# Feed-forward weight line: forming the low halves of some down-projection weight pieces on GpSimd instead of VectorE

A Trainium2 kernel in Tile, reviewed for correctness before it was run.

## The reference

~~~python
import jax, jax.numpy as jnp
from jax import lax
import numpy as np
D_MODEL = 2048
BATCH = 1
SEQ = 256
DEPTH = 1
HEAD_DIM = 128
N_Q_HEADS = D_MODEL // HEAD_DIM
N_KV_HEADS = N_Q_HEADS // 4
Q_PER_KV = N_Q_HEADS // N_KV_HEADS
ATTN_WIDTH = N_Q_HEADS * HEAD_DIM
KV_WIDTH = N_KV_HEADS * HEAD_DIM
AXIS_ROPE_DIM = HEAD_DIM // 2
ROPE_THETA = 10000.0
Q_BLOCK = 128
FOURIER_GROUPS = 8
FOURIER_GROUP_DIM = 128
FOURIER_WIDTH = FOURIER_GROUPS * FOURIER_GROUP_DIM
N_BRANCHES = 2
IN_WIDTH = ATTN_WIDTH + 2 * KV_WIDTH + FOURIER_WIDTH + N_BRANCHES * D_MODEL
SPLIT_POINTS = [ATTN_WIDTH, ATTN_WIDTH + KV_WIDTH, ATTN_WIDTH + 2 * KV_WIDTH,
                ATTN_WIDTH + 2 * KV_WIDTH + FOURIER_WIDTH]
D_FF = ((8 * D_MODEL // 3 + 255) // 256) * 256
MACARON_WEIGHT = 0.5
GRID_W = 64
EPS = 1e-6
kernel_name = "hybrid_gated_fnet_axial_gqa_macaron"
def _rms_norm(x, g):
    xf = x.astype(jnp.float32)
    y = xf * lax.rsqrt(jnp.mean(xf * xf, axis=-1, keepdims=True) + EPS)
    return (y * g.astype(jnp.float32)).astype(x.dtype)
def _swiglu(x, w_gate, w_up, w_down):
    return (jax.nn.silu(x @ w_gate) * (x @ w_up)) @ w_down
def _macaron_ffn(x, pre_g, w_gate, w_up, w_down, post_g):
    return x + MACARON_WEIGHT * _rms_norm(_swiglu(_rms_norm(x, pre_g), w_gate, w_up, w_down), post_g)
def _axial_rope_tables(seq):
    rows = seq // GRID_W
    row = jnp.repeat(jnp.arange(rows, dtype=jnp.float32), GRID_W)
    col = jnp.tile(jnp.arange(GRID_W, dtype=jnp.float32), rows)
    n_freq = AXIS_ROPE_DIM // 2
    inv_freq = ROPE_THETA ** (-jnp.arange(n_freq, dtype=jnp.float32) / n_freq)
    ang_r = row[:, None] * inv_freq
    ang_c = col[:, None] * inv_freq
    return (jnp.cos(ang_r), jnp.sin(ang_r), jnp.cos(ang_c), jnp.sin(ang_c))
def _rotate(xs, cos, sin):
    x1, x2 = jnp.split(xs.astype(jnp.float32), 2, axis=-1)
    c = cos[None, :, None, :]
    s = sin[None, :, None, :]
    return jnp.concatenate([x1 * c - x2 * s, x2 * c + x1 * s], axis=-1)
def _apply_axial_rope(x, tables):
    cos_r, sin_r, cos_c, sin_c = tables
    x_row, x_col = jnp.split(x, 2, axis=-1)
    return jnp.concatenate([_rotate(x_row, cos_r, sin_r), _rotate(x_col, cos_c, sin_c)], axis=-1).astype(x.dtype)
def _blocked_gqa(q, k, v):
    b, s = q.shape[0], q.shape[1]
    n_blk = s // Q_BLOCK
    qb = q.reshape(b, n_blk, Q_BLOCK, N_KV_HEADS, Q_PER_KV, HEAD_DIM).transpose(1, 0, 2, 3, 4, 5)
    scale = HEAD_DIM ** -0.5
    def attend(q_blk):
        sc = jnp.einsum('bqkgd,bskd->bkgqs', q_blk, k, preferred_element_type=jnp.float32) * scale
        p = jax.nn.softmax(sc, axis=-1)
        return jnp.einsum('bkgqs,bskd->bqkgd', p.astype(v.dtype), v)
    o = lax.map(attend, qb)
    return o.transpose(1, 0, 2, 3, 4, 5).reshape(b, s, ATTN_WIDTH)
def _fourier_mix(f):
    b, s = f.shape[0], f.shape[1]
    fg = f.astype(jnp.float32).reshape(b, s, FOURIER_GROUPS, FOURIER_GROUP_DIM)
    mixed = jnp.real(jnp.fft.fft2(fg, axes=(1, 3), norm='ortho'))
    return mixed.reshape(b, s, FOURIER_WIDTH).astype(f.dtype)
def _gated_mixers(h, pre_g, w_in, b_gate, q_norm_g, k_norm_g, w_attn_o, w_fourier, w_out, post_g, rope):
    b, s, _ = h.shape
    u = _rms_norm(h, pre_g)
    q, k, v, f, g = jnp.split(u @ w_in, SPLIT_POINTS, axis=-1)
    q = _apply_axial_rope(_rms_norm(q.reshape(b, s, N_Q_HEADS, HEAD_DIM), q_norm_g), rope)
    k = _apply_axial_rope(_rms_norm(k.reshape(b, s, N_KV_HEADS, HEAD_DIM), k_norm_g), rope)
    v = v.reshape(b, s, N_KV_HEADS, HEAD_DIM)
    y_attn = _blocked_gqa(q, k, v) @ w_attn_o
    y_four = _fourier_mix(f) @ w_fourier
    gates = jax.nn.sigmoid((g.reshape(b, s, N_BRANCHES, D_MODEL) + b_gate).astype(jnp.float32)).astype(h.dtype)
    merged = gates[:, :, 0] * y_attn + gates[:, :, 1] * y_four
    return h + _rms_norm(merged @ w_out, post_g)
def setup_inputs(seed: int = 0) -> dict:
    key = jax.random.key(seed)
    ks = jax.random.split(key, 21)
    def w(k, shape, fan_in):
        return jax.random.normal(k, shape, jnp.float32) * (fan_in ** -0.5)
    def gain(k, shape):
        return 1.0 + 0.05 * jax.random.normal(k, shape, jnp.float32)
    L = DEPTH
    return {
        "x": jax.random.normal(ks[0], (BATCH, SEQ, D_MODEL), jnp.float32),
        "ffn1_pre_g": gain(ks[1], (L, D_MODEL)),
        "ffn1_w_gate": w(ks[2], (L, D_MODEL, D_FF), D_MODEL),
        "ffn1_w_up": w(ks[3], (L, D_MODEL, D_FF), D_MODEL),
        "ffn1_w_down": w(ks[4], (L, D_FF, D_MODEL), D_FF),
        "ffn1_post_g": gain(ks[5], (L, D_MODEL)),
        "mix_pre_g": gain(ks[6], (L, D_MODEL)),
        "w_in": w(ks[7], (L, D_MODEL, IN_WIDTH), D_MODEL),
        "b_gate": 0.1 * jax.random.normal(ks[8], (L, N_BRANCHES, D_MODEL), jnp.float32),
        "q_norm_g": gain(ks[9], (L, HEAD_DIM)),
        "k_norm_g": gain(ks[10], (L, HEAD_DIM)),
        "w_attn_o": w(ks[11], (L, ATTN_WIDTH, D_MODEL), ATTN_WIDTH),
        "w_fourier": w(ks[12], (L, FOURIER_WIDTH, D_MODEL), FOURIER_WIDTH),
        "w_out": w(ks[13], (L, D_MODEL, D_MODEL), D_MODEL),
        "mix_post_g": gain(ks[14], (L, D_MODEL)),
        "ffn2_pre_g": gain(ks[15], (L, D_MODEL)),
        "ffn2_w_gate": w(ks[16], (L, D_MODEL, D_FF), D_MODEL),
        "ffn2_w_up": w(ks[17], (L, D_MODEL, D_FF), D_MODEL),
        "ffn2_w_down": w(ks[18], (L, D_FF, D_MODEL), D_FF),
        "ffn2_post_g": gain(ks[19], (L, D_MODEL)),
    }
def reference(x, ffn1_pre_g, ffn1_w_gate, ffn1_w_up, ffn1_w_down, ffn1_post_g,
              mix_pre_g, w_in, b_gate, q_norm_g, k_norm_g, w_attn_o, w_fourier, w_out, mix_post_g,
              ffn2_pre_g, ffn2_w_gate, ffn2_w_up, ffn2_w_down, ffn2_post_g):
    rope = _axial_rope_tables(x.shape[1])
    h = x
    for l in range(DEPTH):
        h = _macaron_ffn(h, ffn1_pre_g[l], ffn1_w_gate[l], ffn1_w_up[l], ffn1_w_down[l], ffn1_post_g[l])
        h = _gated_mixers(h, mix_pre_g[l], w_in[l], b_gate[l], q_norm_g[l], k_norm_g[l],
                          w_attn_o[l], w_fourier[l], w_out[l], mix_post_g[l], rope)
        h = _macaron_ffn(h, ffn2_pre_g[l], ffn2_w_gate[l], ffn2_w_up[l], ffn2_w_down[l], ffn2_post_g[l])
    return h
_drawn_inputs = setup_inputs
def setup_inputs(seed=0):
    import zlib
    import numpy as np
    out = dict(_drawn_inputs(seed))
    spreads = {}
    factors = {'q_norm_g': 8.0, 'k_norm_g': 8.0, 'ffn2_post_g': 3.685}
    for name, (base, spread) in spreads.items():
        noise = np.random.default_rng([zlib.crc32(name.encode()), seed]).standard_normal(out[name].shape)
        drawn = base * np.exp(spread * noise) if base else spread * noise
        out[name] = __import__('jax').numpy.asarray(drawn.astype(out[name].dtype))
    for name, factor in factors.items():
        out[name] = (out[name] * factor).astype(out[name].dtype)
    return out
~~~

## The kernel before

This version passed the check below.

Parts that the change does not touch are left out, as marked.

~~~python
import math
from contextlib import ExitStack
import numpy as np
import concourse.bass as bass
import concourse.tile as tile
from concourse import mybir
from concourse._compat import with_exitstack
F32 = mybir.dt.float32
F32R = mybir.dt.float32r
BF16 = mybir.dt.bfloat16
I32 = mybir.dt.int32
AF = mybir.ActivationFunctionType
ALU = mybir.AluOpType
AX = mybir.AxisListType
P = 128
D = 2048
S = 256
NT = S // P
KD = D // P
F = 5632
NB = 512
CK = 4
CW = CK * NB
HD = 128
NH = 16
NKV = 4
GROUPS = 8
GH = GROUPS // 2
HW = 64
OW = GH * (HW - 1)
PO = 2 * (HW - 1)
NS = 2 * GH
EW = OW + NS
NYR = 72
EPS = 1e-6
QSCALE = HD ** -0.5
WP = 2
RAW_BUFS = 5
RING = 6
RING_B8 = 2
RAW_B8 = (0, 2, 4, 6)
SPARE = (None, None, "chunk", "u")
SPARE_NEXT = ("b8", None, None, None)
B8 = 12
PLAIN = 2
BY_SEVEN = (0, 1, 2, 4, 5, 6)
CH = 3
WARM = 8
F_AHEAD = 4
ONTO = 2
@with_exitstack
def encoder_layer(
    ctx: ExitStack,
    tc: tile.TileContext,
    x, xgT,
    f1_gate, f1_up, f1_gu, f1_down, f1_post,
    mix_pre, w_in, w_f, b_gate, q_g, k_g, w_ao, w_fo, w_fn, w_out, mix_post,
    f2_pre, f2_gate, f2_up, f2_gu, f2_down, f2_post,
    rope_cos, rope_sin, dft_pos, dft_ch, dft_ones, dft_mid, ident_in,
    out,
):
    nc = tc.nc
    pool = lambda name, bufs, **k: ctx.enter_context(tc.tile_pool(name=name, bufs=bufs, **k))
    const = pool("const", 1)
    wraw = pool("wraw", RAW_BUFS)
    wring = pool("wring", RING)
    b8 = pool("b8", B8)
    chunk = pool("chunk", CH)
    wk = pool("wk", 8)
    xpool = pool("xpool", 3)
    sm = pool("sm", 8)
    pmm = pool("pmm", 5, space=bass.MemoryType.PSUM)
    ptr = pool("ptr", 3, space=bass.MemoryType.PSUM)
    V, A, T = nc.vector, nc.scalar, nc.tensor
    def load(dst, src):
        nc.sync.dma_start(dst, src)
    def big(name, dt=F32, shape=None):
        return b8.tile(shape or [P, D], dt, tag="b8", name=name)
    def work(name, shape=None):
        return wk.tile(shape or [P, NB], F32, tag="wk", name=name)
    def workr(name, shape=None):
        return wk.tile(shape or [P, NB], F32R, tag="wk", name=name)
    def small(name, n):
        if n < 4:
            return sm.tile([P, n], F32, tag="sm" + str(n), name=name)
        return sm.tile([P, 5], F32, tag="sm5", name=name)[:, 0:n]
    latest = {}
    def split(hi, lo, src):
        a = A.activation(hi, src, AF.Copy)
        v = V.tensor_tensor(out=lo, in0=src, in1=hi.bitcast(F32), op=ALU.subtract)
        latest["A"], latest["V"] = a.ins, v.ins
    def mm3(ps, lh, ll, rh, rl, first, last, onto=False):
        T.matmul(ps, lh, rh, start=first, stop=False, skip_group_check=onto)
        T.matmul(ps, lh, rl, start=False, stop=False, skip_group_check=onto)
        return T.matmul(ps, ll, rh, start=False, stop=last, skip_group_check=onto)
    ident = const.tile([P, P], F32, name="ident")
    def piece(src, k0, n, pools=None):
        shape, part = [P, WP, NB], slice(0, n)
        raw = wraw.tile(shape, F32, tag="raw", name="raw")[:, part, :]
        load(raw, src.rearrange("p (k c) -> p k c", k=CK)[:, k0:k0 + n, :])
        pl, th, tl = pools or (wring, "hi", "lo")
        hi = pl.tile(shape, F32R, tag=th, name="whi")[:, part, :]
        lo = pl.tile(shape, F32R, tag=tl, name="wlo")[:, part, :]
        split(hi, lo, raw)
        return [(hi[:, k, :], lo[:, k, :]) for k in range(n)]
    def pieces(src, spare=None):
        whole = {}
        def part(k0):
            if spare in (None, "chunk"):
                return piece(src, k0, WP, (chunk, "ch_hi", "ch_lo") if spare else None)
            if not whole:
                for c in ("h", "l"):
                    shape = [P, CK, NB]
                    whole[c] = big("w" + c, F32R, shape)
            raw = wraw.tile([P, WP, NB], F32, tag="raw", name="raw")
            load(raw[:], src.rearrange("p (k c) -> p k c", k=CK)[:, k0:k0 + WP, :])
            hi, lo = (whole[c][:, k0:k0 + WP, :] for c in "hl")
            split(hi, lo, raw[:])
            return [(hi[:, j, :], lo[:, j, :]) for j in range(WP)]
        return [lambda k0=k0: part(k0) for k0 in range(0, CK, WP)]
    def weights(src, spare=None):
        return [t for load_part in pieces(src, spare) for t in load_part()]
    def rsqrt_steps(ssq, n, inv, name, mult=1.0, pre=None):
        up = (8.0 / 3.0 / mult) ** 2
        a, y, t, w, q, z, t2, w2, r = (small(name + c, n) for c in "aytwqzuvr")
        i = sm.tile([P, n], I32, tag="smi" + str(n), name=name + "i")
        if pre is None:
            yield r, V.tensor_scalar(out=a[:], in0=ssq, scalar1=inv * up, scalar2=EPS * up, op0=ALU.mult, op1=ALU.add)
        else:
            yield r, V.scalar_tensor_tensor(out=a[:], in0=ssq, scalar=inv * up, in1=pre, op0=ALU.mult, op1=ALU.add)
        yield r, V.tensor_scalar(out=i[:], in0=a[:].bitcast(I32), scalar1=1, scalar2=None, op0=ALU.logical_shift_right)
# ... lines 132 to 145 left out
    def transpose4(src, hi_dst, lo_dst):
        pt = ptr.tile([P, 4, P], F32, tag="tr", name="pt")
        for j in range(4):
            T.transpose(pt[:, j, :], src[:, j * P:(j + 1) * P], ident[:])
        split(hi_dst, lo_dst, pt[:])
    def new_chunk(name):
        return (chunk.tile([P, 4, S], F32R, tag="ch_hi", name=name + "h"),
                chunk.tile([P, 4, S], F32R, tag="ch_lo", name=name + "l"))
    def new_u(t):
        return tuple(big(f"u{c}{t}", F32R, [P, KD, P]) for c in "hl")
    def col_block(u, w, nb, between=(), at=()):
        at = list(at)
        ps = [pmm.tile([P, NB], F32, tag="mm", name="pc") for _ in range(NT)]
        step = KD / (len(between) + 1)
        done = 0
        for kg in range(KD // CK):
            wt = weights(w[nb, kg])
            for k in range(CK):
                kk = kg * CK + k
                while at and kk >= at[0][0]:
                    with tc.issue_after(mm.ins):
                        at.pop(0)[1]()
                if done < len(between) and kk >= (done + 1) * step:
                    if between[done]:
                        with tc.issue_after(mm.ins):
                            between[done]()
                    done += 1
# ... lines 173 to 175 left out
    def row_part(ch, wt, t, cb, y, first=False, part=slice(0, NB), onto=False):
        ps = pmm.tile([P, NB], F32, tag="mm", name="pr")[:, part]
        ts = slice(t * P, (t + 1) * P)
        dst = cbs(y[t], cb)[:, part]
        if onto:
            A.activation(ps, dst, AF.Copy)
        for k in range(CK):
            mm = mm3(ps, ch[0][:, k, ts], ch[1][:, k, ts], *(w[:, part] for w in wt[k]), not onto and k == 0, k == CK - 1, onto)
        if onto:
            return mm, ps
        if first:
            A.activation(dst, ps, AF.Copy)
        else:
            V.tensor_tensor(out=dst, in0=ps, in1=dst, op=ALU.add)
        return mm
    def row_block(ch, w, rb, y, first, between=(), inside={}):
        for cb in range(D // NB):
            wt = weights(w[rb, cb])
            if cb < len(between) and between[cb]:
                with tc.issue_after(mm.ins):
                    between[cb]()
            for t in range(NT):
                if (cb, t) in inside:
                    with tc.issue_after(mm.ins):
                        inside[cb, t]()
                mm = row_part(ch, wt, t, cb, y, first)
    def row_blocks(chs, w, rb, y, between=()):
        for cb in range(D // NB):
            if cb < len(between) and between[cb]:
                with tc.issue_after(mm.ins):
                    between[cb]()
            ps = [pmm.tile([P, NB], F32, tag="mm", name="pr") for _ in range(NT)]
            for i, ch in enumerate(chs):
                wt = weights(w[rb + i, cb])
                for t in range(NT):
                    ts = slice(t * P, (t + 1) * P)
                    for k in range(CK):
                        mm = mm3(ps[t][:], ch[0][:, k, ts], ch[1][:, k, ts], *wt[k],
                                 i == 0 and k == 0, i == len(chs) - 1 and k == CK - 1)
            for t in range(NT):
                A.activation(cbs(y[t], cb), ps[t][:], AF.Copy)
    def last_rows(ch, w, rb, y, norm, nxt=None, w_next=None):
        ws = [weights(w[rb, cb], spare=SPARE[cb]) for cb in range(D // NB)]
        def row(t, cb):
            mm, ps = row_part(ch, ws[cb], t, cb, y, onto=True)
            norm.block(t, cb, ps)
            return mm
        if nxt is None:
            for t in range(NT):
                for i, (lo, n) in enumerate(norm.parts):
                    cb, part = lo // NB, slice(lo % NB, lo % NB + n)
                    _, ps = row_part(ch, ws[cb], t, cb, y, part=part, onto=True)
                    norm.block(t, i, ps)
                norm.sums(t)
                norm.scale(t)
                for i in range(len(norm.parts)):
# ... lines 232 to 235 left out
        for cb in range(D // NB):
            row(0, cb)
        norm.sums(0)
        def give(t, *bs):
            for b in bs:
# ... lines 241 to 243 left out
        def turn_behind(mm, t, *bs):
            with tc.issue_after(mm.ins):
                for b in bs:
                    nxt.turn(t, b)
        ps = [pmm.tile([P, NB], F32, tag="mm", name="pc") for _ in range(NT)]
        def col(t, kg):
            for k in range(kg * CK, kg * CK + CK):
                hi, lo = wn[k // WP][k % WP]
                mm = mm3(ps[t][:], nxt.u[t][0][:, k, :], nxt.u[t][1][:, k, :], hi, lo, k == 0, k == KD - 1)
            return mm
        def more(kg, i):
            wn.append(parts[kg][i]())
        with tc.manual_schedule(engines={mybir.EngineType.DVE}):
            more(1, 0)
            norm.scale(0)
# ... lines 259 to 269 left out
            more(2, 0)
            norm.sums(1)
            nxt.squares(0)
            def in_chain():
# ... lines 274 to 277 left out
                turn_behind(mm, 0, 3)
            norm.scale(1, beside=in_chain())
            col(0, 1)
            more(3, 0)
# ... lines 282 to 300 left out
    class PostNorm:
        def __init__(self, y, h, g_post, half, store=None):
            self.y, self.h, self.g, self.half, self.store = y, h, g_post, half, store
            ends = [0, 512, 1024, 1536, 1792, D] if store else range(0, D + 1, NB)
            self.parts = [(a, b - a) for a, b in zip(ends, ends[1:])]
            self.ssq = [small(f"ssq{t}", len(self.parts)) for t in range(NT)]
# ... lines 307 to 310 left out
        def block(self, t, i, ps):
# ... lines 312 to 314 left out
            if self.store:
                A.activation(y, ps, AF.Copy)
                nc.gpsimd.tensor_tensor(out=y, in0=y, in1=self.part(self.g, i), op=ALU.mult)
                return
            m = V.tensor_tensor(out=y, in0=ps, in1=self.part(self.g, i), op=ALU.mult)
            tc.add_manual_dep(m.ins, sq.ins.name, mybir.DependencyInfo(mybir.DependencyClass.Sync, mybir.DependencyReason.DATA),
                              reason="one reader of a PSUM bank at a time")
        def sums(self, t):
            up = (8.0 / 3.0 / self.half) ** 2
            tot = small("tot", 1)
            V.tensor_reduce(out=tot[:], in_=self.ssq[t][:, 0:len(self.parts) - 1], axis=AX.X, op=ALU.add)
            self.pre[t] = small("pre", 1)
            V.tensor_scalar(out=self.pre[t][:], in0=tot[:], scalar1=up / D, scalar2=EPS * up, op0=ALU.mult, op1=ALU.add)
        def scale(self, t, beside=()):
            beside = iter(beside)
            last = self.ssq[t][:, len(self.parts) - 1:len(self.parts)]
            for self.c[t], _ in rsqrt_steps(last, 1, 1.0 / D, "c", self.half, pre=self.pre[t][:]):
                next(beside, None)
            for _ in beside:
                pass
        def add(self, t, i):
# ... lines 336 to 340 left out
    class NextInput:
# ... lines 342 to 346 left out
        def turn(self, t, b):
            if t not in self.u:
                self.u[t] = new_u(t)
            bs = slice(4 * b, 4 * b + 4)
# ... lines 351 to 365 left out
    class Forms:
# ... lines 367 to 369 left out
        def put(self, src):
            out, n = [], src.shape[1]
            while len(out) < n:
                if self.used == self.size:
# ... lines 374 to 376 left out
                    else:
                        rest = xpool.tile([P, 4, P], F32R, tag="xt", name="frest")
                        self.rooms, self.used, self.size = [rest[:, 0:2, :], rest[:, 2:4, :]], 0, 2
                a = len(out)
                m = min(n - a, self.size - self.used)
                hi, lo = (r[:, self.used:self.used + m, :] for r in self.rooms)
                split(hi, lo, src[:, a:a + m, :])
                out += [(hi[:, i, :], lo[:, i, :]) for i in range(m)]
                self.used += m
            return out
        def rows(self):
            pt = ptr.tile([P, NT, P], F32, tag="tr", name="pt")
# ... lines 389 to 392 left out
            self.r = work("r", [P, S])
            A.activation(self.r[:], pt[:].rearrange("p t c -> p (t c)"), AF.Copy)
        def chunk(self, kg):
            ks = slice(kg * CK, (kg + 1) * CK)
            a = chunk.tile([P, CK, S], F32, tag="ch_hi", name="un")
            for t in range(NT):
                V.tensor_tensor(out=a[:, :, t * P:(t + 1) * P], in0=self.u[t][0][:, ks, :].bitcast(F32),
                                in1=self.u[t][1][:, ks, :].bitcast(F32), op=ALU.add)
            V.tensor_tensor(out=a[:], in0=a[:], in1=self.r[:].unsqueeze(1).to_broadcast([P, CK, S]), op=ALU.mult)
            for q in range(CK // 2):
                pair = kg * CK // 2 + q
                if pair in BY_SEVEN:
                    f = chunk.tile([P, 7, P], F32, tag="ch_lo", name="sf")
                    k0, k1 = 2 * q, 2 * q + 1
                    a11, a12, a21, a22 = a[:, k0, 0:P], a[:, k1, 0:P], a[:, k0, P:S], a[:, k1, P:S]
                    A.activation(f[:, 0:2, :], a[:, k0:k1 + 1, 0:P], AF.Copy)
                    A.activation(f[:, 2, :], a22, AF.Copy, scale=-1.0)
                    V.tensor_tensor(out=f[:, 3, :], in0=a21, in1=a22, op=ALU.add)
                    V.tensor_tensor(out=f[:, 4, :], in0=f[:, 3, :], in1=a11, op=ALU.subtract)
                    V.tensor_tensor(out=f[:, 5, :], in0=a11, in1=a21, op=ALU.subtract)
                    V.tensor_tensor(out=f[:, 6, :], in0=a12, in1=f[:, 4, :], op=ALU.subtract)
                    self.seven[pair] = self.put(f[:])
                else:
                    four = self.put(a[:, 2 * q:2 * q + 2, :].rearrange("p k (t c) -> p (k t) c", t=NT))
                    for i in range(2):
                        self.plain[2 * pair + i] = four[NT * i:NT * i + NT]
    turn = {"n": 0, "more": False}
    def ring(src):
        n = src.shape[1]
        i = turn["n"] = (turn["n"] + 1) % (RING + RING_B8)
        if turn["more"] and i % 4 == 1:
            both = big("w2", F32R, [P, 2, WP, NB])
            hi, lo = both[:, 0], both[:, 1]
        else:
            hi = wring.tile([P, WP, NB], F32R, tag="hi", name="whi")
            lo = wring.tile([P, WP, NB], F32R, tag="lo", name="wlo")
        split(hi[:, 0:n, :], lo[:, 0:n, :], src)
        return [(hi[:, i, :], lo[:, i, :]) for i in range(n)]
    def raw_piece(src, i):
        raw = wraw.tile([P, WP, NB], F32, tag="raw", name="raw")
        load(raw[:], src.rearrange("p (i k c) -> p i k c", k=WP, c=NB)[:, i])
        return raw
    class Line:
        def __init__(self):
            self.queue, self.held = [], False
        def feed(self, ready, use, *then, hold=False):
            while len(self.queue) >= RING + RING_B8 * turn["more"]:
                self.next()
            self.queue.append([ready, use, then, hold])
            if not self.held:
                self.prepare()
        def prepare(self):
            for step in self.queue:
                if step[0]:
                    weights, step[0] = step[0](), None
                    step[1] = lambda use=step[1], weights=weights: use(weights)
        def next(self):
            if self.queue[0][0]:
                self.prepare()
            _, use, then, self.held = self.queue.pop(0)
            use()
            for work_ in then:
                work_()
        def end(self):
            while self.queue:
                self.next()
    def swiglu(line, forms, w, hs):
        ps, begun, x = {}, set(), {}
        def mul(n, a, b, last=False):
            if n not in ps:
                ps[n] = ptr.tile([P, NB], F32, tag="tr", name="pc") if n in ("p5", "p7", "p1") else                     pmm.tile([P, NB], F32, tag="mm", name="pc")
            mm3(ps[n][:], *a, *b, n not in begun, last)
            begun.add(n)
        def raw(pair, i):
            return raw_piece(w[pair // 2], pair % 2 * 2 + i)
        def plain(pair, i, *then, hold=False):
            def use(b):
                for t in range(NT):
                    for j in range(2):
                        k = 2 * pair + j
                        mul("gu"[i] + str(t), forms.plain[k][t], b[j], k == KD - 1)
            line.feed(lambda: ring(raw(pair, i)[:]), use, *then, hold=hold)
        def minus(out, a, b):
            V.tensor_tensor(out=out, in0=a, in1=b, op=ALU.subtract)
        def add(out, a, b):
            if out not in x:
                x[out] = work(out)
            V.tensor_tensor(out=x[out][:], in0=ps[a][:], in1=x[b][:], op=ALU.add)
        def copy():
            x["x1"] = work("x1")
            A.activation(x["x1"][:], ps["p1"][:], AF.Copy)
        def silu(t):
            g = x["x" + "13"[t]]
            A.activation(g[:], g[:], AF.Silu)
        def times(t):
            g, up = x["x" + "13"[t]], x["x" + "25"[t]]
            V.tensor_tensor(out=up[:], in0=up[:], in1=g[:], op=ALU.mult)
            hs.append(up)
        def seven(pair, between=None, *then):
            a11, a12, na22, s1, s2, s3, s4 = forms.seven[pair]
            end = pair == BY_SEVEN[-1]
            h = {}
            def first():
                t = chunk.tile([P, WP, NB], F32, tag=("ch_hi", "ch_lo")[BY_SEVEN.index(pair) % 2], name="t13")
                if turn["more"] and pair in RAW_B8:
                    four = big("raw4", F32, [P, 2 * WP, NB])
                    load(four[:], w[pair // 2].rearrange("p (i k c) -> p i k c", i=2, c=NB)[:, pair % 2])
                    ra, rb = four[:, 0:WP, :], four[:, WP:, :]
                    minus(t[:], four[:, 1:3, :], ra)
                else:
                    ra, rb = raw(pair, 0), raw(pair, 1)
                    minus(t[:, 0, :], ra[:, 1, :], ra[:, 0, :])
                    minus(t[:, 1, :], rb[:, 0, :], ra[:, 1, :])
                h.update(ra=ra, rb=rb, t=t)
                b = ring(rb[:])
                minus(ra[:, 1, :], rb[:, 0, :], t[:, 0, :])
                return b
            def second():
                b = ring(h["t"][:])
                minus(h["t"][:, 0, :], h["ra"][:, 1, :], h["rb"][:, 1, :])
                return b
            def two(n, a, m, b, last):
                def use(ws):
                    mul(n, a, ws[0], last)
                    mul(m, b, ws[1], last)
                return use
            line.feed(first, two("u0", s4, "g0", a12, False))
            line.feed(second, two("p5", s1, "p7", s3, end), hold=end)
            if between:
                between()
            line.feed(lambda: ring(h["ra"][:]), two("p1", a11, "p6", s2, end), *then[0:2], hold=end)
            line.feed(lambda: ring(h["t"][:, 0:1, :]), lambda ws: mul("g1", na22, ws[0]), *then[2:], hold=end)
        sums = [copy, lambda: add("x2", "p6", "x1"), lambda: add("x3", "p7", "x2"), lambda: add("x2", "p5", "x2"),
                lambda: add("x5", "p5", "x3")]
        gates = [lambda: add("x1", "g0", "x1"), lambda: add("x3", "g1", "x3"), lambda: silu(0), lambda: silu(1)]
        ups = [lambda: add("x2", "u0", "x2"), lambda: times(0), lambda: add("x5", "u1", "x5"), lambda: times(1)]
        for kg in range(KD // CK):
            a, b = 2 * kg, 2 * kg + 1
            if kg == KD // CK - 1:
                seven(a, None, *sums)
                plain(b, 0, *gates, hold=True)
                plain(b, 1, *ups)
            elif b in BY_SEVEN:
                seven(a)
                seven(b)
            else:
                seven(a, lambda: plain(b, 0))
                plain(b, 1)
    def row_line(line, ch, w, rb, y, first, ahead):
        rooms = {(0, 0): (ptr, "tr"), (1, 0): (ptr, "tr"), (1, 1): (ptr, "tr")} if not first else {}
        ps = {}
        def onto(cb):
            return cb >= ONTO and not first
        def place(cb, t):
            pool, tag = rooms.get((cb, t), (pmm, "mm"))
            ps[cb, t] = pool.tile([P, NB], F32, tag=tag, name="pr")
        def use(b, cb, i):
            if i == 0 and cb in ahead:
                ahead[cb]()
            for t in range(NT):
                if i == 0 and not onto(cb):
                    place(cb, t)
            if i == 1 and cb + 2 < D // NB and onto(cb + 2):
                for t in range(NT):
                    place(cb + 2, t)
                    A.activation(ps[cb + 2, t][:], cbs(y[t], cb + 2), AF.Copy)
            for t in range(NT):
                for j in range(WP):
                    k = i * WP + j
                    mm3(ps[cb, t][:], ch[0][:, k, t * P:(t + 1) * P], ch[1][:, k, t * P:(t + 1) * P], *b[j],
                        k == 0 and not onto(cb), k == CK - 1, onto(cb))
        def out(t, cb):
            dst = cbs(y[t], cb)
            if first or onto(cb):
                A.activation(dst, ps[cb, t][:], AF.Copy)
            else:
                part = work("part")
                A.activation(part[:], ps[cb, t][:], AF.Copy)
                nc.gpsimd.dma_start(dst, part[:], accum_op=ALU.add)
        for cb in range(D // NB):
            for i in range(CK // WP):
                line.feed(lambda i=i, cb=cb: ring(raw_piece(w[rb, cb], i)[:]),
                          lambda b, cb=cb, i=i: use(b, cb, i),
                          *([lambda t=t, cb=cb: out(t, cb) for t in range(NT)] if i == CK // WP - 1 else []))
    def ffn(u, rs, wg, wu, wgu, wd, yname, tail, gate0, w_next=None, early=()):
        nblk = F // NB
        forms = Forms(u, rs)
        def turn_h(ch, hs):
            for t in range(NT):
                ts = slice(t * P, (t + 1) * P)
                transpose4(hs[t], ch[0][:, :, ts], ch[1][:, :, ts])
        chs = []
        for f in range(PLAIN):
            if f == 0:
                pg = gate0()
                pu = col_block(u, wu, 0, between=early)
            else:
                pg = col_block(u, wg, f, between=[forms.rows, lambda: forms.chunk(0), lambda: forms.chunk(1)])
                pu = col_block(u, wu, f, between=[lambda: forms.chunk(2)])
            hs = []
            for t in range(NT):
                sg = work("sg")
                A.activation(sg[:], pg[t][:], AF.Silu, scale=rs[t][:, 0:1])
                h = work("h")
                V.scalar_tensor_tensor(out=h[:], in0=pu[t][:], scalar=rs[t][:, 0:1], in1=sg[:],
                                       op0=ALU.mult, op1=ALU.mult)
                hs.append(h)
            chs.append(new_chunk("hT"))
            if f == 0:
                turn_h(chs[0], hs)
        y = [big(yname + str(t)) for t in range(NT)]
        line = Line()
        end = []
        with tc.manual_schedule(engines={mybir.EngineType.DVE, mybir.EngineType.Activation, mybir.EngineType.PE}):
            for f in range(PLAIN, nblk + 1):
                def ahead(hs=hs, f=f):
                    chs.append(new_chunk("hT")) if f > PLAIN else None
                    turn_h(chs[-1], hs)
                before = {D // NB - 1: ahead}
# ... lines 612 to 615 left out
                turn["more"] = PLAIN <= f - 1 < nblk - 1
                row_line(line, chs[-1] if f > PLAIN else chs[0], wd, f - 2, y, f == PLAIN, before)
                if f < nblk:
                    hs = []
                    turn["more"] = True
                    swiglu(line, forms, wgu[f - PLAIN], hs)
            line.end()
        norm, nxt = end
        return last_rows(chs[-1], wd, nblk - 1, y, norm, nxt, w_next), nxt
# ... lines 625 to 627 left out
    zero = wk.tile([P, NB], BF16, tag="wk", name="zero")
    V.memset(zero[:], 0.0)
    idle = [pmm.tile([P, NB], F32, tag="mm", name="idle") for _ in range(5)]
# ... lines 631 to 634 left out
    def gate0():
        ps = [pmm.tile([P, NB], F32, tag="mm", name="pc") for _ in range(NT)]
        for kk, n in [(0, 1), (1, 1)] + [(k, 2) for k in range(2, KD, 2)]:
            wt = piece(f1_gate[0, kk // CK], kk % CK, n)
            xt = xpool.tile([P, 2, S + 1], F32, tag="xt", name="xt")[:, 0:n, :]
            load(xt, xgT[:, kk:kk + n, :])
            xv = xt[:, :, 0:S].rearrange("p k (t c) -> p k t c", t=NT)
            for k in range(n):
                for t in range(NT):
                    uh, ul = u[t][0][:, kk + k, :], u[t][1][:, kk + k, :]
                    A.activation(uh, xv[:, k, t, :], AF.Copy, scale=xt[:, k, S:S + 1])
                    V.scalar_tensor_tensor(out=ul, in0=xv[:, k, t, :], scalar=xt[:, k, S:S + 1],
                                           in1=uh.bitcast(F32), op0=ALU.mult, op1=ALU.subtract)
                    mm3(ps[t][:], uh, ul, *wt[k], kk + k == 0, kk + k == KD - 1)
            if kk == 8:
# ... lines 650 to 667 left out
    spill = [nc.dram_tensor(f"h_spill{t}", [P, D], F32, kind="Internal").ap() for t in range(NT)]
# ... lines 669 to 677 left out
    def tables():
        for nm, g in (("q", gq), ("k", gk)):
            gc = const.tile([P, NT, HD], F32, name="gc" + nm)
            gs = const.tile([P, NT, HD], F32, name="gs" + nm)
# ... lines 682 to 690 left out
    def norm_rope(ps, nm, t):
# ... lines 692 to 699 left out
        for j, c in enumerate(heads):
            A.activation(q[:, c], ps[t][:, c], AF.Copy, scale=r[:, j:j + 1])
        q3 = q[:].rearrange("p (j c) -> p j c", j=4)
        o = work("o")
# ... lines 704 to 716 left out
    o0 = const.tile([P, KD], F32, name="o0")
    dcol = const.tile([P, GROUPS // 2 + 1], F32, name="dcol")
    def fold_tokens(b):
        a, e, o = work("ua"), work("ue"), work("uo")
        A.activation(a[:], cbs(nxt.y[0], b), AF.Copy, scale=rs[0][:, 0:1])
        for dst, op in ((e, ALU.add), (o, ALU.subtract)):
            V.scalar_tensor_tensor(out=dst[:], in0=cbs(nxt.y[1], b), scalar=rs[1][:, 0:1], in1=a[:], op0=ALU.mult, op1=op)
        bs = slice(4 * b, 4 * b + 4)
        for n, src in enumerate((e, o)):
            pt = ptr.tile([P, 4, P], F32, tag="tr", name="pt")
            for j in range(4):
                T.transpose(pt[:, j, :], src[:, j * P:(j + 1) * P], ident[:])
            split(ueo[n][0][:, bs, :], ueo[n][1][:, bs, :], pt[:])
            if n == 1:
                A.activation(o0[:, bs], pt[:, :, 0], AF.Copy, scale=-1.0 / math.sqrt(S * P))
    def turn_k(t):
        ts = slice(t * P, (t + 1) * P)
# ... lines 734 to 738 left out
    WE, WO = P + 2, P
    dps = const.tile([P, 2, WE + WO], F32R, name="dps")
    split(dps[:, 0, :], dps[:, 1, :], constant(dft_pos, WE + WO)[:])
    dcs = const.tile([P, 2, 2 * P], F32R, name="dcs")
    split(dcs[:, 0, :], dcs[:, 1, :], constant(dft_ch, 2 * P)[:])
    odd = const.tile([P, WE], F32R, name="odd")
    A.activation(odd[:], constant(dft_ones[:, 0:WE], WE)[:], AF.Copy)
    first = const.tile([P, P], F32R, name="first")
    A.activation(first[:], constant(dft_ones[:, WE:WE + P], P)[:], AF.Copy)
    alt = xpool.tile([P, GROUPS // 2, NYR], F32R, tag="xt", name="alt")
    A.activation(alt[:].rearrange("p a b -> p (a b)"), constant(dft_ones[:, WE + P:], GROUPS // 2 * NYR)[:], AF.Copy)
    mid = xpool.tile([NS, 2 * P + 2 * NYR], F32R, tag="xt", name="mid")
    mraw = work("mraw", [NS, 2 * P + 2 * NYR])
    load(mraw[:], dft_mid)
    A.activation(mid[:], mraw[:], AF.Copy)
    fs, fraw = [], {}
    z2 = xpool.tile([P, 2, EW], F32, tag="xt", name="zs")
    zs = [z2[:, b, :] for b in range(2)]
    pfold = {}
    def add_on_the_way(dst, src):
        nc.gpsimd.dma_start(dst, src, accum_op=ALU.add)
    def load_f(k):
        raw = chunk.tile([P, 2, NB], F32, tag=("ch_hi", "ch_lo")[k % 2], name="fraw")
# ... lines 762 to 765 left out
    def fold_f(k):
        if k == 0:
            pfold[0] = pmm.tile([P, NB], F32, tag="mm", name="pe")
            pfold[1] = ptr.tile([P, NB], F32, tag="tr", name="pe")
        if k + F_AHEAD < KD:
            load_f(k + F_AHEAD)
        raw = fraw.pop(k)
        with tc.issue_after(latest["V"]):
            V.scalar_tensor_tensor(out=raw[:, :, EW:NB], in0=raw[:, :, EW:NB], scalar=-2.0, in1=raw[:, :, 0:OW],
                                   op0=ALU.mult, op1=ALU.add)
        hi = wring.tile([P, 2, NB], F32R, tag="hi", name="whi")
        lo = wring.tile([P, 2, NB], F32R, tag="lo", name="wlo")
        split(hi[:], lo[:], raw[:])
        e, o = slice(0, EW), slice(EW, NB)
        for b in range(2):
            mm = mm3(pfold[b][:, e], ueo[0][0][:, k, :], ueo[0][1][:, k, :], hi[:, b, e], lo[:, b, e], k == 0, False)
            with tc.issue_after(mm.ins):
                mm3(pfold[b][:, o], ueo[1][0][:, k, :], ueo[1][1][:, k, :], hi[:, b, o], lo[:, b, o], False, k == KD - 1)
        with tc.issue_after(latest["V"]):
            if k == 0:
                V.tensor_scalar(out=z2[:], in0=raw[:, :, e], scalar1=o0[:, k:k + 1], scalar2=None, op0=ALU.mult)
            else:
                V.scalar_tensor_tensor(out=z2[:], in0=raw[:, :, e], scalar=o0[:, k:k + 1], in1=z2[:],
                                       op0=ALU.mult, op1=ALU.add)
        if k == KD - 1:
            fs.extend(chunk.tile([P, 2, NB], F32R, tag="ch_" + c, name="f" + c[0]) for c in ("hi", "lo"))
            for b in range(2):
                split(fs[0][:, b, :], fs[1][:, b, :], pfold[b][:])
    folds = list(range(KD))
    def folds_at(n):
        now = [folds.pop(0) for _ in range(n)]
        return [(1 + i * KD // n, lambda k=k: fold_f(k)) for i, k in enumerate(now)]
    foT = []
    def fourier_positions(b):
        zh, zl = workr("zh", [P, EW]), workr("zl", [P, EW])
        split(zh[:], zl[:], zs[b])
        pa = ptr.tile([P, NB], F32, tag="tr", name="pa")
# ... lines 803 to 811 left out
        po = ptr.tile([P, NB], F32, tag="tr", name="pa")
# ... lines 813 to 822 left out
    def fourier_channels(b, i, a):
        (ah, al), (oh, ol) = a
        j = 2 * b + i
        if j == 0:
            foT.append(new_chunk("foT"))
            pmid[0] = ptr.tile([P, NB], F32, tag="tr", name="pn")
        pb = ptr.tile([P, NB], F32, tag="tr", name="pb")
# ... lines 830 to 848 left out
    mids = const.tile([NYR, P], F32R, name="mids")
# ... lines 850 to 858 left out
    def attn_scores(j, ch, t, ps):
# ... lines 860 to 862 left out
        for hh in range(2):
            sc = ptr.tile([P, 2, S], F32, tag="tr", name="sc")
# ... lines 865 to 880 left out
    def attn_parts(j, ps, ch):
        held, po = [], {}
        def turn_p(hh, i):
            pt = ptr.tile([P, NT, S], F32, tag="tr", name="pt")
# ... lines 885 to 890 left out
        def values(hh, i, ph, pl):
            if i == 0:
                po[hh] = ptr.tile([P, 2, S], F32, tag="tr", name="po")
# ... lines 894 to 913 left out
    def fourier_weights(cb):
        acc = xpool.tile([P, NB], F32, tag="xt", name="acc")
        nraw, wn = xpool.tile([P, NB], F32, tag="xt", name="nraw"), workr("wn")
# ... lines 917 to 920 left out
        for j in range(4):
            raw = wraw.tile([P, 2, NB], F32, tag="raw", name="raw")
# ... lines 923 to 926 left out
            hi = wring.tile([P, 2, NB], F32R, tag="hi", name="whi")
            lo = wring.tile([P, 2, NB], F32R, tag="lo", name="wlo")
# ... lines 929 to 936 left out
    def fourier_out(cb):
        acc, nraw, wn, forms = ready.pop(cb)
        pe, po = (pmm.tile([P, NB], F32, tag="mm", name="pf") for _ in range(2))
# ... lines 940 to 1018 left out
    spill2 = [nc.dram_tensor(f"h2_spill{t}", [P, D], F32, kind="Internal").ap() for t in range(NT)]
# ... lines 1020 to 1032 left out
_OUTS = [((S, D), "float32")]
def _constants():
# ... lines 1035 to 1037 left out
    col = np.tile(np.arange(64, dtype=f32), rows)
# ... lines 1039 to 1110 left out
def kernel(**inputs):
# ... lines 1112 to 1141 left out
    for name, a in arrays.items():
        feeds["in_" + name] = a
        args[name] = nc.dram_tensor("in_" + name, a.shape, mybir.dt.from_np(a.dtype), kind="ExternalInput").ap()
    args["out"] = nc.dram_tensor("out_0_dram", (S, D), F32, kind="ExternalOutput").ap()
# ... lines 1146 to 1150 left out
~~~

## The change

Each fp32 weight piece is split into a float32r high part on ScalarE and a low remainder on VectorE, and VectorE is crowded where one SwiGLU block ends and the next down-projection begins. For the two row pieces listed in `BY_POOL`, the change emits only the high part when the piece is prepared and queues the subtraction in `late`. `low_parts` then issues those subtractions on GpSimd, tied behind the first of the PSUM-reading sums, so that they run beside VectorE's sums and are ready before the row matmuls need them.

~~~diff
--- before.py
+++ after.py
@@ -46,8 +46,9 @@
 BY_SEVEN = (0, 1, 2, 4, 5, 6)
 CH = 3
 WARM = 8
 F_AHEAD = 4
+BY_POOL = ((0, 1), (1, 0))
 ONTO = 2
 @with_exitstack
 def encoder_layer(
     ctx: ExitStack,
@@ -416,19 +417,30 @@
                     four = self.put(a[:, 2 * q:2 * q + 2, :].rearrange("p k (t c) -> p (k t) c", t=NT))
                     for i in range(2):
                         self.plain[2 * pair + i] = four[NT * i:NT * i + NT]
     turn = {"n": 0, "more": False}
-    def ring(src):
+    late = []
+    def ring(src, later=False):
         n = src.shape[1]
         i = turn["n"] = (turn["n"] + 1) % (RING + RING_B8)
         if turn["more"] and i % 4 == 1:
             both = big("w2", F32R, [P, 2, WP, NB])
             hi, lo = both[:, 0], both[:, 1]
         else:
             hi = wring.tile([P, WP, NB], F32R, tag="hi", name="whi")
             lo = wring.tile([P, WP, NB], F32R, tag="lo", name="wlo")
-        split(hi[:, 0:n, :], lo[:, 0:n, :], src)
+        if later:
+            A.activation(hi[:], src, AF.Copy)
+            late.append((lo, src, hi))
+        else:
+            split(hi[:, 0:n, :], lo[:, 0:n, :], src)
         return [(hi[:, i, :], lo[:, i, :]) for i in range(n)]
+    def low_parts(after):
+        while late:
+            lo, src, hi = late.pop(0)
+            op = nc.gpsimd.tensor_tensor(out=lo[:], in0=src, in1=hi[:].bitcast(F32), op=ALU.subtract)
+            tc.add_manual_dep(op.ins, after.name, mybir.DependencyInfo(mybir.DependencyClass.Sync, mybir.DependencyReason.DATA),
+                              reason="beside sums that read PSUM")
     def raw_piece(src, i):
         raw = wraw.tile([P, WP, NB], F32, tag="raw", name="raw")
         load(raw[:], src.rearrange("p (i k c) -> p i k c", k=WP, c=NB)[:, i])
         return raw
@@ -476,9 +488,9 @@
             V.tensor_tensor(out=out, in0=a, in1=b, op=ALU.subtract)
         def add(out, a, b):
             if out not in x:
                 x[out] = work(out)
-            V.tensor_tensor(out=x[out][:], in0=ps[a][:], in1=x[b][:], op=ALU.add)
+            return V.tensor_tensor(out=x[out][:], in0=ps[a][:], in1=x[b][:], op=ALU.add).ins
         def copy():
             x["x1"] = work("x1")
             A.activation(x["x1"][:], ps["p1"][:], AF.Copy)
         def silu(t):
@@ -521,9 +533,9 @@
             if between:
                 between()
             line.feed(lambda: ring(h["ra"][:]), two("p1", a11, "p6", s2, end), *then[0:2], hold=end)
             line.feed(lambda: ring(h["t"][:, 0:1, :]), lambda ws: mul("g1", na22, ws[0]), *then[2:], hold=end)
-        sums = [copy, lambda: add("x2", "p6", "x1"), lambda: add("x3", "p7", "x2"), lambda: add("x2", "p5", "x2"),
+        sums = [copy, lambda: low_parts(add("x2", "p6", "x1")), lambda: add("x3", "p7", "x2"), lambda: add("x2", "p5", "x2"),
                 lambda: add("x5", "p5", "x3")]
         gates = [lambda: add("x1", "g0", "x1"), lambda: add("x3", "g1", "x3"), lambda: silu(0), lambda: silu(1)]
         ups = [lambda: add("x2", "u0", "x2"), lambda: times(0), lambda: add("x5", "u1", "x5"), lambda: times(1)]
         for kg in range(KD // CK):
@@ -570,9 +582,9 @@
                 A.activation(part[:], ps[cb, t][:], AF.Copy)
                 nc.gpsimd.dma_start(dst, part[:], accum_op=ALU.add)
         for cb in range(D // NB):
             for i in range(CK // WP):
-                line.feed(lambda i=i, cb=cb: ring(raw_piece(w[rb, cb], i)[:]),
+                line.feed(lambda i=i, cb=cb: ring(raw_piece(w[rb, cb], i)[:], later=not first and (cb, i) in BY_POOL),
                           lambda b, cb=cb, i=i: use(b, cb, i),
                           *([lambda t=t, cb=cb: out(t, cb) for t in range(NT)] if i == CK // WP - 1 else []))
     def ffn(u, rs, wg, wu, wgu, wd, yname, tail, gate0, w_next=None, early=()):
         nblk = F // NB
~~~

## The check

The check is the build for the chip, then a run in the instruction-level simulator with its race detector on. The run must end, and the outputs must be finite and agree with the reference within bounds. The ways it can end:

A. it passes
B. a data race: two accesses to the same memory (SBUF, PSUM or DRAM) that nothing orders, a PSUM bank conflict among them
C. a semaphore race: a wait that different increments can meet, or an increment or clear that is not ordered with a wait and can change what the wait sees
D. deadlock or hang: instructions wait on each other for ever, whether the build finds the cycle, the simulator stops, or the run times out
E. NaN or inf turns up in an output or on the way
F. wrong values: finite, but they differ from the reference by more than the check allows
G. a read of memory that was never written or still holds another tile's data, or an access out of bounds
H. the build refuses the kernel: no space, an operand or instruction that the hardware rules do not allow, or a check of the builder such as low-precision accumulation
I. the chip stops the program with an error

## The review, before the run

**Who writes the deferred low parts.** `ring(..., later=True)` writes only `hi` and appends `(lo, src, hi)` to `late`. The only writer of that `lo` is `low_parts`. It is called from one place, the second entry of `sums`, which runs when the third step of `seven(6)` is popped. The reader is `mm3`, through `T.matmul(ps, lh, rl, ...)`. The scheme is sound only if both pieces are prepared before that pop, on every trip.

**Steady trips, f = 3 to 10.** `turn["more"]` is True, so the line holds 8 steps. Number the steps S1=0, S2=1, S3=2, S4=3, P0=4, P1=5, R0=6, R1=7, R2=8 and so on. S2, S3, S4 and P0 carry `hold`.
- Feeding R1 pops step -1, and R1 is prepared.
- Feeding R2 pops S1, which is not held, and R2 is prepared.
- Feeding R3 pops S2, and the line becomes held.
- Feeding R4 pops S3, which runs `copy` and then `low_parts(add(...))`.

`late` then holds exactly R1=(0,1) and R2=(1,0). Both low parts are written in program order before their uses. These trips are safe.

**First trip, f = 2.** `first` is True, so `later` is False. Safe.

**Last trip, f = nblk = 11.** `turn["more"] = PLAIN <= f - 1 < nblk - 1` gives 10 < 10, which is False, so the depth falls to 6. `first` is False, so `BY_POOL` still applies. The queue enters with 8 steps, -2 to 5.
- Feeding R0 pops -2, -1 and S1, and R0 is prepared.
- Feeding R1 pops S2. The line is held, so R1 is not prepared.
- Feeding R2 pops S3. `low_parts` runs with `late` empty, and R2 is not prepared.
- Feeding R3 pops S4, and feeding R4 pops P0.
- Feeding R5 pops P1, which releases the hold. `prepare()` now calls `ring(later=True)` for R1 and R2, so `hi` is written and `lo` is only queued.
- Feeding R6 pops R0, and feeding R7 pops R1, whose matmuls read `lo`. R2 follows in `line.end()`.

No swiglu follows at f = 11, and neither `line.end()` nor `last_rows` drains `late`. The matmuls of rb = 9, pieces (0,1) and (1,0), therefore read `wring` low tiles that nothing has written. Those slots have already served earlier pieces, so the bytes are another tile's stale data.

**Carry-over.** `late` lives outside `ffn`. The two leftovers of the first feed-forward are drained in the second one, at its first S3. That write comes long after the matmuls that needed it, and it keeps two `raw`, two `hi` and two `lo` slots alive through the mixer. With 4 of 6 ring slots left, `fourier_weights`, which takes four pairs, could also starve. A read ahead of the write that grants a slot might show up as a build deadlock too. The second feed-forward's own leftovers are never written.

**Found safe.**
- Manual dependency: `add_manual_dep(op.ins, after.name, ...)` has the same direction as in `PostNorm.block`, and `add` now returns `.ins`.
- GpSimd operands: `lo`, `src` and `hi` are all in SBUF. The Trainium skill's PSUM page bars GpSimd from PSUM, and nothing here touches it.
- Raw slots in steady trips: R1 and R2 keep two of five raw buffers until the Pool subtraction. R3 onwards is prepared only after the hold, so no cycle appears.
- Order of first writes of tag `lo` in steady trips: no other low tile is made between R1's preparation and `low_parts`.
- Shapes: row pieces are always `WP` wide, so the unsliced `hi[:]` and `lo[:]` match `src`. The `both[:, 0]` and `both[:, 1]` views work the same way.
- Numerics: the same subtraction and float32r output as `split`.

**Least trusted place.** `later=not first and (cb, i) in BY_POOL` does not exclude the trip where the line shrinks to six. A condition on `turn["more"]` would have closed it.

A 4%, B 3%, C 1%, D 17%, E 3%, F 3%, G 64%, H 5%, I 0%.
Forecast: G.

## The result

The version deadlocked.

~~~text
DeadlockException: Deadlock detected!
Tile whi_6349 (needed by I-6351, InstActivation from kernel.py::90) is waiting for a slot of tag 'hi' of pool 'wring' (bufs=6); all of that tag's slots are held by whi_5819, whi_5824, whi_6142, whi_6253, whi_6285, whi_6316.
Tile raw_6524 (needed by I-6525, InstDMACopy from kernel.py::77) is waiting for a slot of tag 'raw' (without tag= or offset=, a tile's tag is its name) of pool 'wraw' (bufs=5); all of that tag's slots are held by raw_5817, raw_5822, raw_6347, raw_6355, raw_6518.
Tile fraw_7201 (needed by I-7202, InstDMACopy from kernel.py::77) is waiting for a slot of tag 'ch_hi' of pool 'chunk' (bufs=3); all of that tag's slots are held by fraw_6762, fraw_6768, fraw_7087.
Tile fraw_7258 (needed by I-7259, InstDMACopy from kernel.py::77) is waiting for a slot of tag 'ch_lo' of pool 'chunk' (bufs=3); all of that tag's slots are held by fraw_6765, fraw_6771, fraw_7144.
If the tiles on a line above must be live at the same time, raise bufs= for their tag or give some of them another tag.
  line 1158, in kernel: with tile.TileContext(nc) as tc:
~~~

## The repair

A later version passed the same check. Against the failing version:

~~~diff
--- before.py
+++ after.py
@@ -577,19 +577,19 @@
             dst = cbs(y[t], cb)
             if first or onto(cb):
                 A.activation(dst, ps[cb, t][:], AF.Copy)
             else:
                 part = work("part")
                 A.activation(part[:], ps[cb, t][:], AF.Copy)
                 nc.gpsimd.dma_start(dst, part[:], accum_op=ALU.add)
         for cb in range(D // NB):
             for i in range(CK // WP):
-                line.feed(lambda i=i, cb=cb: ring(raw_piece(w[rb, cb], i)[:], later=not first and (cb, i) in BY_POOL),
+                line.feed(lambda i=i, cb=cb: ring(raw_piece(w[rb, cb], i)[:], later=turn["more"] and not first and (cb, i) in BY_POOL),
                           lambda b, cb=cb, i=i: use(b, cb, i),
                           *([lambda t=t, cb=cb: out(t, cb) for t in range(NT)] if i == CK // WP - 1 else []))
     def ffn(u, rs, wg, wu, wgu, wd, yname, tail, gate0, w_next=None, early=()):
         nblk = F // NB
         forms = Forms(u, rs)
         def turn_h(ch, hs):
             for t in range(NT):
                 ts = slice(t * P, (t + 1) * P)
                 transpose4(hs[t], ch[0][:, :, ts], ch[1][:, :, ts])
~~~

## Why

**The fault.** `late` is filled at one point and drained at another, and on one trip the drain comes first. `ring(..., later=True)` writes `hi` and queues `(lo, src, hi)`. Only `low_parts` issues the subtraction, from the second entry of `sums`, which hangs on the third step of `seven(6)`.

Call the last block's steps S1 to S4, P0 and P1, and the row pieces R0 to R7. `BY_POOL` names R1 and R2.

- **Trips f = 3 to 10:** the line holds eight steps. R1 and R2 are prepared when they are fed, before S3 is popped, so `late` holds both when it is drained.
- **Trip f = 11:** `PLAIN <= f - 1 < nblk - 1` is 10 < 10, so `turn["more"]` is False and the depth is six. Feeding R0 pops three steps. Feeding R1 pops S2, whose `hold` stops preparation. Feeding R2 pops S3, so `low_parts` finds `late` empty. Feeding R5 pops P1 and releases the hold. Only then are R1 and R2 prepared and their subtractions queued.

`late` is defined outside `ffn`, so the next drain is S3 of trip f = 3 in the second feed-forward, after the mixer.

**How the message arises.** The numbers run through tiles and instructions alike: raw_6524 is needed by I-6525. raw_5817 and raw_5822 are five apart. That is room for a raw tile, a DMA, `hi`, `lo` and one activation, with no subtraction. whi_5819 and whi_5824 are therefore the leftovers R1 and R2. The waiting `fraw` tiles, numbered later, belong to the mixer's folds, so these leftovers come from the first feed-forward.

In code order the holders 5819 and 5824 come first and the waiter whi_6349 follows. The holders' last reader, the GpSimd subtraction, comes later still, behind an `add` of the second feed-forward. That feed-forward needs the mixer's result, which needs the waiter. This closes the cycle.

The other four slots fit `last_rows`. `SPARE_NEXT` moves only kg = 0 to `b8`, so kg 1 to 3 take 3 × 2 = 6 pieces from a ring of `RING = 6`. With two slots held, the fifth piece waits. whi_6142, whi_6253, whi_6285 and whi_6316 would be the first four and whi_6349 the fifth. These four probably stay held because `col(1, ...)` still has to read them, while its input waits on VectorE work ordered behind the fifth piece's subtraction by `manual_schedule`. Part of that code is left out, so this is inference.

The waits for `raw` and `fraw` look like consequences. Two `raw` slots are held by the leftovers, and raw_6347 belongs to the blocked piece. `fold_f` also needs `wring` slots.

**The unwritten read.** On that trip the matmuls of R1 and R2 read `lo` tiles that no earlier instruction writes. The message names no `wlo`. No `hi` of R3 to R7 is among the holders, although their matmuls follow those of R1 on a PE whose order is fixed there. So the scheduler seems to have passed those reads, and the slots stopped it afterwards. What the simulator would have said is not run.

**The repair.** The only change is `later=turn["more"] and not first and (cb, i) in BY_POOL`. `turn["more"]` is read when the piece is prepared. On trip 11 it is False until the line ends, so R1 and R2 go through `split` and nothing is left in `late`. This is a cure: it removes both the held slots and the reads of unwritten low halves. `low_parts`, the manual dependency, the changed return of `add` and the GpSimd subtraction stay as they were, and that version passed, so they are not at fault.

## On a chip

The build stops, so there is no program to run on a chip. In the code, the matmuls of two pieces of the last-but-one row block read low halves that nothing had formed, so the sums could not be trusted. This rests on the code alone.

## The review in hindsight

The review named the cause and the trip, and it proposed the condition that the repair uses, but it chose G over D. The step that went wrong is "Those slots have already served earlier pieces, so the bytes are another tile's stale data." It assumed that the build finishes. A tile gets its slot at its first write, so these `lo` tiles had no slot at that point. For the same reason "two `lo` slots alive through the mixer" is wrong; what stays alive is `raw` and `hi`.

Its carry-over paragraph held the deciding point: two of six `hi` slots are kept until the second feed-forward. It looked for the starvation in `fourier_weights`, whose four pairs for one `cb` would just fit, and called it something that "could also" happen. Counting what the code in between takes would have pointed to it: in `last_rows`, `SPARE_NEXT` leaves three kg of two pieces each to `wring`, which is six. Six plus two is more than `RING = 6` if the six are live together, and slots are checked when the kernel is built, before any simulated read.

## What to carry to other kernels

When work is queued in a list and drained at another step, check on every trip that filling comes before draining, above all on the trip where the queue depth changes or the loop ends. A leftover that outlives its phase also holds the tiles it will read, so count those slots against what the following code needs from the same tag. When a fault gives both an unwritten read and slots held too long, remember that slot deadlocks are found at the build, before any simulated read.
